# A change to a kernel

A Trainium2 kernel in Tile. Each change is traced through the code before it is run; then its result is given, and at the end why.

## The inputs

From the reference program:

~~~python
D_MODEL = 1024
BATCH = 1
SEQ = 512
DEPTH = 2
CTX_LEN = 256
GRID_W = 64
EPS = 1e-6
N_MOD = 9
D_FF = 2816
FNET_GROUPS = 4
FNET_GROUP_DIM = 128
FNET_DIM = FNET_GROUPS * FNET_GROUP_DIM
NA_HEADS = 8
NA_HEAD_DIM = 64
NA_DIM = NA_HEADS * NA_HEAD_DIM
NA_KH = 8
NA_KW = 16
AB_IN_DIM = FNET_DIM + 3 * NA_DIM
AB_OUT_DIM = FNET_DIM + NA_DIM
MLA_HEADS = 8
MLA_NOPE = 128
MLA_ROPE = 64
MLA_V = 128
MLA_Q_RANK = 384
MLA_KV_RANK = 128
MLA_IN_DIM = MLA_Q_RANK + MLA_KV_RANK + MLA_ROPE
ROPE_BASE = 10000.0
Q_BLOCK = 128
N_EVEN = (DEPTH + 1) // 2
N_ODD = DEPTH // 2
kernel_name = "hybrid_fnet_natten_mla_macaron_dit"
_drawn_inputs = setup_inputs
def setup_inputs(seed: int = 0) -> dict:
    key = jax.random.key(seed)
    ks = jax.random.split(key, 24)
    f32 = jnp.float32
    def nrm(k, shape, std):
        return jax.random.normal(k, shape, f32) * std
    return {
        "x": nrm(ks[0], (BATCH, SEQ, D_MODEL), 1.0),
        "c": nrm(ks[1], (BATCH, D_MODEL), 1.0),
        "ctx": nrm(ks[2], (BATCH, CTX_LEN, D_MODEL), 1.0),
        "c_ctx": nrm(ks[3], (D_MODEL,), 1.0),
        "ada_w": nrm(ks[4], (DEPTH, D_MODEL, N_MOD * D_MODEL), 0.5 * D_MODEL ** -0.5),
        "ada_b": nrm(ks[5], (DEPTH, N_MOD * D_MODEL), 0.02),
        "norm_g": 1.0 + nrm(ks[6], (DEPTH, 3, D_MODEL), 0.02),
        "ffn_w_gate": nrm(ks[7], (DEPTH, 2, D_MODEL, D_FF), D_MODEL ** -0.5),
        "ffn_w_up": nrm(ks[8], (DEPTH, 2, D_MODEL, D_FF), D_MODEL ** -0.5),
        "ffn_w_down": nrm(ks[9], (DEPTH, 2, D_FF, D_MODEL), D_FF ** -0.5),
        "ab_w_in": nrm(ks[10], (N_EVEN, D_MODEL, AB_IN_DIM), D_MODEL ** -0.5),
        "ab_rpb": nrm(ks[11], (N_EVEN, NA_HEADS, 2 * NA_KH - 1, 2 * NA_KW - 1), 0.1),
        "ab_w_out": nrm(ks[12], (N_EVEN, AB_OUT_DIM, D_MODEL), AB_OUT_DIM ** -0.5),
        "mla_w_in": nrm(ks[13], (N_ODD, D_MODEL, MLA_IN_DIM), D_MODEL ** -0.5),
        "mla_g_q": 1.0 + nrm(ks[14], (N_ODD, MLA_Q_RANK), 0.02),
        "mla_g_kv": 1.0 + nrm(ks[15], (N_ODD, MLA_KV_RANK), 0.02),
        "mla_w_uq": nrm(ks[16], (N_ODD, MLA_Q_RANK, MLA_HEADS * (MLA_NOPE + MLA_ROPE)), MLA_Q_RANK ** -0.5),
        "mla_w_uk": nrm(ks[17], (N_ODD, MLA_KV_RANK, MLA_HEADS * MLA_NOPE), MLA_KV_RANK ** -0.5),
        "mla_w_uv": nrm(ks[18], (N_ODD, MLA_KV_RANK, MLA_HEADS * MLA_V), MLA_KV_RANK ** -0.5),
        "mla_w_o": nrm(ks[19], (N_ODD, MLA_HEADS * MLA_V, D_MODEL), (MLA_HEADS * MLA_V) ** -0.5),
        "final_g": 1.0 + nrm(ks[20], (D_MODEL,), 0.02),
    }
def setup_inputs(seed=0):
    import zlib
    import numpy as np
    out = dict(_drawn_inputs(seed))
    spreads = {}
    factors = {'ctx': 2.76,
     'norm_g': 8.0,
     'ab_rpb': 8.0,
     'mla_g_q': 8.0,
     'mla_g_kv': 8.0,
     'final_g': 2.956}
    for name, (base, spread) in spreads.items():
        noise = np.random.default_rng([zlib.crc32(name.encode()), seed]).standard_normal(out[name].shape)
        drawn = base * np.exp(spread * noise) if base else spread * noise
        out[name] = __import__('jax').numpy.asarray(drawn.astype(out[name].dtype))
    for name, factor in factors.items():
        out[name] = (out[name] * factor).astype(out[name].dtype)
    return out
~~~

## The kernel

This version passes the check below. Parts that the changes do not touch are left out, as marked.

~~~python
from contextlib import ExitStack, contextmanager
import numpy as np
import concourse.bass as bass
import concourse.tile as tile
from concourse import mybir
from concourse.masks import make_identity
F32 = mybir.dt.float32
F32R = mybir.dt.float32r
AF = mybir.ActivationFunctionType
ALU = mybir.AluOpType
AX = mybir.AxisListType
P = 128
D = 1024
KD = D // P
SEQ = 512
CTX = 256
T = SEQ + CTX
FF = 2816
NF = FF // P
EPS = 1e-6
NEG = -1e30
LAT = (0, SEQ, 0)
CTXG = (SEQ, CTX, 1)
BOTH = (LAT, CTXG)
HALVES = ((0, 256, 0), (256, 256, 0))
NH = 260
NC = 130
def _program(tc, A, stages=None):
    nc = tc.nc
    es = ExitStack()
    PS = bass.MemoryType.PSUM
# ... lines 32 to 39 stand in the diff
    @contextmanager
    def psum_scope(**tags):
        with ExitStack() as st:
            old = dict(psum)
            for tag, bufs in tags.items():
                psum[tag] = pool("ps_" + tag, bufs, st, space=PS)
            yield
            psum.clear()
            psum.update(old)
    def bgt():
        return psum["bg"].tile([P, 1024], F32, name="bg")
    def smt(tag="sm"):
        return psum[tag].tile([P, 512], F32, name=tag)
    ident = const.tile([P, P], F32, name="ident")
    make_identity(nc, ident)
    ones = const.tile([P, P], F32, name="ones")
    nc.vector.memset(ones, 1.0)
    eps = const.tile([P, 1], F32, name="eps")
    nc.vector.memset(eps, EPS)
    def cload(name, shape):
        t = const.tile(shape, F32, name="c_" + name)
        nc.scalar.dma_start(t, A[name])
        return t
    cond = cload("cond", [P, KD, 2])
    adab = cload("ada_b", [P, 2, 9 * KD, 2])
    ng = cload("norm_g", [P, 6, KD, 2])
    fg = cload("final_g", [P, KD])
    gq = cload("mla_g_q", [P, 3])
# ... lines 68 to 78 stand in the diff
        nc.scalar.copy(onesel[:, v, :, v:v + 1], ones[:, 0:4].rearrange("p (a b) -> p a b", b=1))
    xk = []
    for k in range(KD):
        xk.append(const.tile([P, T], F32, name=f"x{k}"))
    def xload(k, g):
        sl = slice(g[0], g[0] + g[1])
        nc.sync.dma_start(xk[k][:, sl], A["xT"][k][:, sl])
    mod = [[const.tile([P, KD, 2], F32, name=f"mod{l}_{m}") for m in range(9)] for l in range(2)]
    amul = [[const.tile([P, KD, 2], F32, name=f"am{l}_{j}") for j in range(3)] for l in range(2)]
# ... lines 88 to 101 stand in the diff
            nc.vector.scalar_tensor_tensor(amul[l][j], mod[l][m], 1.0, ng[:, 3 * l + j],
# ... lines 103 to 156 stand in the diff
        for i, s in enumerate(srcs):
            if i == 0:
                nc.scalar.activation(acc[:, :n], s, AF.Square)
            else:
                sq = np_.tile([P, 512], F32, name="sq", bufs=2)
                nc.scalar.activation(sq[:, :n], s, AF.Square)
                adder.tensor_tensor(acc[:, :n], acc[:, :n], sq[:, :n], op=ALU.add)
        nt = n // P
        pst = smt(tag)
        for i in range(nt):
            nc.tensor.matmul(pst[:, i:i + 1], acc[:, i * P:(i + 1) * P], ones[:, 0:1], start=True, stop=True)
        st = tiny.tile([P, 12], F32, name="st")
        v, r, y = st[:, 0:nt], st[:, 4:4 + nt], st[:, 8:8 + nt]
        nc.vector.tensor_scalar(v, pst[:, 0:nt], 1.0 / dim, EPS, op0=ALU.mult, op1=ALU.add)
        nc.scalar.activation(r, pst[:, 0:nt], AF.Sqrt, scale=1.0 / dim, bias=eps)
        nc.vector.reciprocal(r, r)
        nc.vector.tensor_tensor(y, r, r, op=ALU.mult)
        nc.vector.tensor_tensor(y, y, v, op=ALU.mult)
        nc.vector.tensor_scalar(y, y, -0.5, 1.5, op0=ALU.mult, op1=ALU.add)
        nc.vector.tensor_tensor(r, r, y, op=ALU.mult)
        dg = np_.tile([P, 512], F32, name="dg", bufs=1)
        for i in range(nt):
            nc.vector.tensor_scalar(dg[:, i * P:(i + 1) * P], ident, st[:, 4 + i:5 + i], None, op0=ALU.mult)
        pb = smt(tag)
        nc.tensor.matmul(pb[:, :n], ones, dg[:, :n], start=True, stop=True)
        return pb
    def norm(l, j, groups, hh, hl, np_):
        a = amul[l][j]
        sh = mod[l][3 * j]
        def one(t0, n, v, tag):
            with tc.high_priority(offset=400):
                pb = rms_rows([xk[k][:, t0:t0 + n] for k in range(KD)], n, D, np_, nc.gpsimd, tag)
            for k in range(KD):
                s = slice(t0, t0 + n)
                tmp = np_.tile([P, 512], F32, name="tmp", bufs=2)
                nc.vector.scalar_tensor_tensor(tmp[:, :n], xk[k][:, s], a[:, k, v:v + 1], pb[:, :n],
                                               op0=ALU.mult, op1=ALU.mult)
                hi, lo = hx(hh, k, t0, n), hx(hl, k, t0, n)
                nc.scalar.activation(hi, tmp[:, :n], AF.Identity, bias=sh[:, k, v:v + 1])
                nc.vector.scalar_tensor_tensor(lo, tmp[:, :n], sh[:, k, v:v + 1], hi.bitcast(F32),
# ... lines 197 to 206 stand in the diff
            order = [(k, groups[0], b) for k in range(KD) for b in both]
            order += [(k, g, b) for g in groups[1:] for b in both for k in range(KD)]
# ... lines 209 to 226 stand in the diff
    def hpool(stack):
        hp = [pool(f"hp{g}", 1, stack) for g in range(2)]
        out = []
        for z in "hl":
            out.append([[hp[g].tile([P, n], F32R, name=f"h{z}{g}{k}") for k in range(KD)]
                        for g, n in enumerate((SEQ, CTX))])
# ... lines 233 to 304 stand in the diff
        st = ExitStack()
        ap = pool("ap", 4, st, side="right")
        vst = ExitStack()
        a_acts = []
        with ExitStack() as s1:
            np_ = pool("np", 1, s1)
            hh, hl = hpool(s1)
            norm(0, 1, BOTH, hh, hl, np_)
            with ExitStack() as s2:
                tb = pool("tb", 1, s2)
                ft = pool("ft", 1, s2)
                qp = pool("qp", 1, s2)
                cdh = tb.tile([P, 256], F32R, name="cdh")
                cdl = tb.tile([P, 256], F32R, name="cdl")
                cnh = tb.tile([P, 4, 2, NH], F32R, name="cnh")
# ... lines 320 to 336 stand in the diff
                    proj(p, w, hh, hl, BOTH, group_major)
                    return p
                def qk(c, which, pq=None):
                    if pq is None:
                        pq, = project([4 + 4 * which + c])
                    qh = qp.tile([P, T], F32R, name="qh")
                    ql = qp.tile([P, T], F32R, name="ql")
                    if which == 0:
                        nc.scalar.activation(qh, pq[:, :T], AF.Copy, scale=0.125)
                        nc.vector.scalar_tensor_tensor(ql, pq[:, :T], 0.125, qh.bitcast(F32),
                                                       op0=ALU.mult, op1=ALU.subtract)
                        for i, t in enumerate((qh, ql)):
# ... lines 349 to 356 left out
                def fourier(pu):
# ... lines 358 to 360 left out
                    ah = ap.tile([P, T], F32R, name="ah")
                    al = ap.tile([P, T], F32R, name="al")
                    for (base, nt, ch, cl, m, half) in ((0, 4, cnh, cnl, NH, 260), (SEQ, 2, cch, ccl, NC, 129)):
# ... lines 364 to 374 left out
                        for z in (1, 0):
                            for tt in range(nt):
                                cs = slice(tt * 256 + z * P, tt * 256 + (z + 1) * P)
# ... lines 378 to 382 left out
                        a32 = np_.tile([P, 512], F32, name="sq", bufs=2)
# ... lines 384 to 387 left out
                    a_acts.append((ah, al))
                for g in range(4):
                    pq = None
                    if g == 0:
                        pu, pq = project([0, 4], True)
                        tables()
                    else:
                        pu, = project([g])
                    fourier(pu)
                    qk(g, 0, pq)
                    qk(g, 1)
            vp = pool("vp", 1, vst, side="right")
            V = vp.tile([P, 6, 8, P], F32R, name="V")
            for half in range(2):
                wv = [wload(A["ab_v"][half, kk]) for kk in range(2)]
                for tp2 in range(3):
                    pv = smt()
# ... lines 405 to 414 stand in the diff
                        hs = slice(4 * half, 4 * half + 4)
                        split(V[:, tt, hs, 0:64], V[:, tt, hs, 64:128], src)
        return st, ap, a_acts, vst, V, dq, dk
    def na(state):
        st, ap, a_acts, vst, V, dq, dk = state
        gate = mod[0][5]
        with ExitStack() as s3:
            kp = pool("kp", 3, s3)
            np2 = pool("np2", 3, s3)
            pp = pool("pp", 2, s3)
            op = pool("op", 1, s3)
            lo_h, hi_h = slice(0, 64), slice(64, 128)
            def stacks(c, e):
                hs = slice(64 * e, 64 * e + 64)
# ... lines 429 to 536 left out
                ah = ap.tile([P, T], F32R, name="ah")
                al = ap.tile([P, T], F32R, name="al")
# ... lines 539 to 559 left out
    def mla():
        gate = mod[1][5]
        scale = 192.0 ** -0.5
        lo_h, hi_h = slice(0, 64), slice(64, 128)
        with ExitStack() as st:
# ... lines 565 to 586 left out
            with ExitStack() as s1:
# ... lines 588 to 601 left out
                pb = rms_rows(zq, SEQ, 384, np_, nc.gpsimd)
# ... lines 603 to 609 left out
                pr, = zproj([4], BOTH)
                zr = zp.tile([P, T], F32, name="zr")
                nc.scalar.copy(zr, pr[:, :T])
                for (t0, n, v) in BOTH:
                    s = slice(t0, t0 + n)
                    pb = rms_rows([kv32[:, s]], n, 128, np_)
                    nc.vector.scalar_tensor_tensor(kv32[:, s], kv32[:, s], gkv[:, 0:1], pb[:, :n],
                                                   op0=ALU.mult, op1=ALU.mult)
                split(kvh, kvl, kv32)
                kr32 = zp.tile([P, SEQ], F32, name="kr32")
                rope(kr32, zr[:, 0:SEQ], zp)
                split(krh[:, 0:SEQ], krl[:, 0:SEQ], kr32)
                split(krh[:, SEQ:T], krl[:, SEQ:T], zr[:, SEQ:T])
                ptk = bgt()
                for i in range(6):
                    nc.tensor.transpose(ptk[:, i * P:(i + 1) * P], kv32[:, i * P:(i + 1) * P], ident)
                split(cth.rearrange("p a b -> p (a b)"), ctl.rearrange("p a b -> p (a b)"), ptk[:, :T])
            qa = pool("qa", 1, st)
            bp = pool("bp", 2, st)
            up = pool("up", 2, st)
            qall = []
# ... lines 631 to 644 stand in the diff
                    for e in range(2):
                        es_ = slice(e * 512, (e + 1) * 512)
# ... lines 647 to 654 stand in the diff
                    rope(r32, zr_, qp)
                    qre = qa.tile([P, SEQ], F32R, name=f"qre{c}")
                    qro = qa.tile([P, SEQ], F32R, name=f"qro{c}")
                    nc.scalar.copy(qre[lo_h], r32[lo_h])
                    nc.scalar.copy(qro[hi_h], r32[hi_h])
                    nc.vector.tensor_tensor(qre[hi_h], r32[lo_h], qre[lo_h].bitcast(F32), op=ALU.subtract)
                    nc.vector.tensor_tensor(qro[lo_h], r32[hi_h], qro[hi_h].bitcast(F32), op=ALU.subtract)
# ... lines 662 to 671 stand in the diff
                    queries(c)
# ... lines 673 to 683 stand in the diff
                    qr = hi_h if e else lo_h
                    qs = qro if e else qre
                    ah = ap.tile([P, SEQ], F32R, name="ah")
                    al = ap.tile([P, SEQ], F32R, name="al")
                    for hb in range(2):
                        pTh = pp.tile([P, 6, 256], F32R, name="pTh")
                        pTl = pp.tile([P, 6, 256], F32R, name="pTl")
                        for b2 in range(2):
                            b = 2 * hb + b2
                            bs = slice(b * P, (b + 1) * P)
                            b2s = slice(b2 * P, (b2 + 1) * P)
                            qc = slice(e * 512 + b * P, e * 512 + (b + 1) * P)
                            ps = bgt()
                            for (t0, n, v) in BOTH:
                                s = slice(t0, t0 + n)
                                o = ps[:, s]
# ... lines 700 to 728 left out
                        cs = slice(e * P, (e + 1) * P)
# ... lines 730 to 734 left out
            for c in range(4):
                acts = attend(c)
                wts = [wload(A["mla_o"][2 * c + i]) for i in range(2)]
                if c < 3:
                    down(acts, wts, gate, (LAT,))
                else:
                    for hv in HALVES:
                        down(acts, wts, gate, (hv,))
    def final():
        with ExitStack() as st:
            np_ = pool("np", 1, st)
            fp = pool("fp", 4, st)
            for (t0, n, v) in HALVES:
                sl = slice(t0, t0 + n)
                pb = rms_rows([xk[k][:, sl] for k in range(KD)], n, D, np_, nc.gpsimd, "sm" if t0 else "nr")
                for k in range(KD):
                    o = fp.tile([P, 512], F32, name="o")
                    nc.vector.scalar_tensor_tensor(o[:, :n], xk[k][:, sl], fg[:, k:k + 1], pb[:, :n],
                                                   op0=ALU.mult, op1=ALU.mult)
                    nc.sync.dma_start(A["out"][k][:, sl], o[:, :n])
    if stages and stages[0] != "f0":
# ... lines 756 to 762 stand in the diff
                    for m in range(9):
                        for _ in gemv(l, m, gp):
                            pass
    todo = stages or ("f0", "m0", "f1", "f2", "m1", "f3")
# ... lines 767 to 773 stand in the diff
        with psum_scope(sm=2, ss=3, tps=2, po=1):
# ... lines 775 to 783 stand in the diff
            ffn(1, 1, (LAT,), HALVES)
        final()
    es.close()
def _perm(a):
    return a.reshape(8, 64, -1).transpose(1, 0, 2).reshape(512, -1)
def _tables():
    t = {}
    d = np.arange(128, dtype=np.float64)
    ang = 2 * np.pi * ((d[:, None] * d[None]) % 128) / 128
    t["t_cd"] = np.concatenate([np.cos(ang), np.sin(ang)], 1).astype(np.float32)
    tp = np.arange(512)
# ... lines 795 to 801 stand in the diff
    t["t_cc"] = cc.reshape(2, 128, 2 * NC).transpose(1, 0, 2).reshape(128, 4 * NC).astype(np.float32)
    half = 32
    inv = np.float32(10000.0) ** (-np.arange(0, half, 2, dtype=np.float32) / np.float32(half))
    row = (nat // 64).astype(np.float32)
    col = (nat % 64).astype(np.float32)
    ar = (row[:, None] * inv[None]).astype(np.float32)
    ac = (col[:, None] * inv[None]).astype(np.float32)
    ang = np.concatenate([ar, ar, ac, ac], 1).astype(np.float64)
    sgn = np.concatenate([-np.ones(16), np.ones(16), -np.ones(16), np.ones(16)])
    cos = np.cos(ang).T.astype(np.float32)
    sin = (np.sin(ang) * sgn).T.astype(np.float32)
# ... lines 813 to 815 left out
def _na_bias(rpb):
    out = np.full((8, 128, 2, 256), NEG, np.float32)
# ... lines 818 to 837 left out
def _layout(i):
    A = {}
# ... lines 840 to 872 left out
def kernel(**inputs):
# ... lines 874 to 877 left out
    A = {n: nc.dram_tensor("in_" + n, a.shape, F32, kind="ExternalInput").ap() for n, a in arrays.items()}
    A["out"] = nc.dram_tensor("out", (KD, P, SEQ), F32, kind="ExternalOutput").ap()
# ... lines 880 to 884 left out
~~~

## The check

Each version is built for the chip and then run in the instruction-level simulator with its race detector on. The run must end, and the outputs must be finite and agree with the reference within bounds. A version can fail by a data race, a semaphore race, a deadlock, NaN or inf, wrong values, a read of memory that it has not written, or a refusal by the build. The simulator fills memory that was never written with NaN and refuses most reads of bytes that still belong to an earlier tile. Tile gives a tile its slot at its first write; tiles of one tag take their slots in the order in which the code first writes them, while other ready work may be reordered; a deadlock over slots is found when the kernel is built.

## Change 1, to the kernel above

~~~diff
--- before.py
+++ after.py
@@ -32,8 +32,8 @@
     def pool(name, bufs, stack=es, **kw):
         return stack.enter_context(tc.tile_pool(name=name, bufs=bufs, **kw))
     const = pool("const", 1)
-    w32p = pool("w32p", 3)
-    wp = pool("wp", 4)
+    w32p = pool("w32p", 6)
+    wp = pool("wp", 8)
     dram = pool("dram", 1, space=bass.MemoryType.DRAM)
     tiny = pool("tiny", 6)
     psum = {}
@@ -68,11 +68,13 @@
     gkv = cload("mla_g_kv", [P, 1])
     sc = const.tile([P, KD, 2], F32, name="sc")
     nc.scalar.activation(sc, cond, AF.Silu)
-    sel = const.tile([P, KD, 4, 32], F32R, name="sel")
-    nc.vector.memset(sel.bitcast(F32), 0.0)
-    for q in range(4):
-        nc.scalar.copy(sel[:, :, q, 0:2], sc)
-        nc.vector.tensor_tensor(sel[:, :, q, 2:4], sc, sel[:, :, q, 0:2].bitcast(F32), op=ALU.subtract)
+    def make_sel(p):
+        sel = p.tile([P, KD, 4, 32], F32R, name="sel")
+        nc.vector.memset(sel.bitcast(F32), 0.0)
+        for q in range(4):
+            nc.scalar.copy(sel[:, :, q, 0:2], sc)
+            nc.vector.tensor_tensor(sel[:, :, q, 2:4], sc, sel[:, :, q, 0:2].bitcast(F32), op=ALU.subtract)
+        return sel
     onesel = const.tile([P, 2, 4, 32], F32R, name="onesel")
     nc.vector.memset(onesel.bitcast(F32), 0.0)
     for v in range(2):
@@ -88,14 +90,26 @@
     def split(hi, lo, src, eng=None):
         nc.scalar.copy(hi, src)
         (eng or nc.vector).tensor_tensor(lo, src, hi.bitcast(F32), op=ALU.subtract)
-    def wload(src, cols=1024, pool=None, ring=None):
-        pool = pool or wp
-        w = (ring or w32p).tile([P, 1024], F32, name="w32")
-        nc.sync.dma_start(w[:, :cols], src)
-        hi = pool.tile([P, 1024], F32R, name="whi", bufs=None if pool is wp else 2)
-        lo = pool.tile([P, 1024], F32R, name="wlo", bufs=None if pool is wp else 2)
-        split(hi[:, :cols], lo[:, :cols], w[:, :cols])
+    def wsplit(src, cols=512):
+        hi = wp.tile([P, 512], F32R, name="whi")
+        lo = wp.tile([P, 512], F32R, name="wlo")
+        split(hi[:, :cols], lo[:, :cols], src)
         return hi, lo
+    def wraw(src, ring=None):
+        w = (ring or w32p).tile([P, 512], F32, name="w32")
+        w = w[:, :src.shape[-1]]
+        nc.sync.dma_start(w, src)
+        return w
+    def wload(src, ring=None):
+        cols = src.shape[-1]
+        out = []
+        for c in range(0, cols, 512):
+            n = min(512, cols - c)
+            out.append(wsplit(wraw(src[:, c:c + n], ring), n))
+        return out
+    def wcols(w, c0, n=P):
+        t, o = divmod(c0, 512)
+        return [z[:, o:o + n] for z in w[t]]
     def mod_done(l, m):
         j, kind = divmod(m, 3)
         if kind == 1:
@@ -103,54 +117,69 @@
                                            op0=ALU.add, op1=ALU.mult)
         if kind == 2 and j != 1:
             nc.vector.tensor_scalar(mod[l][m], mod[l][m], 0.5, None, op0=ALU.mult)
-    def mod_spread(l, m, ps, ncol, tpool):
-        t = tpool.tile([P, 1024], F32, name="gt", bufs=1)
+    def mod_spread(l, m, ps, ncol, tpool, half=None):
+        cols = 1024 if half is None else 512
+        k0 = 4 * (half or 0)
+        ks = slice(k0, k0 + cols // P)
+        t = tpool.tile([P, cols], F32, name="gt", bufs=1)
         nc.vector.transpose(t, ps)
         tv = t.rearrange("p (n q j) -> p n q j", q=4, j=32)
         for q in range(4):
             r = slice(32 * q, 32 * q + 32)
-            o = mod[l][m][r]
-            nc.vector.tensor_tensor(o, tv[r, :, q, 0:2], adab[r, l, m * KD:(m + 1) * KD, :], op=ALU.add)
+            o = mod[l][m][r, ks]
+            nc.vector.tensor_tensor(o, tv[r, :, q, 0:2], adab[r, l, m * KD + ks.start:m * KD + ks.stop, :],
+                                    op=ALU.add)
             if ncol == 4:
                 nc.vector.tensor_tensor(o, o, tv[r, :, q, 2:4], op=ALU.add)
-        mod_done(l, m)
-    def gemv_first(tpool, ring):
+        if half != 0:
+            mod_done(l, m)
+    def gemv_first(sel, tpool, ring):
         for m in (1, 0):
             ps = bgt()
             for k in range(KD):
-                wh, wl = wload(A["ada_w"][0, k * P:(k + 1) * P, m * D:(m + 1) * D], ring=ring)
+                w = wload(A["ada_w"][0, k * P:(k + 1) * P, m * D:(m + 1) * D], ring=ring)
                 xload(k, LAT if m == 1 else CTXG)
                 st_ = sel[:, k].rearrange("p a b -> p (a b)")
                 for half in range(2):
                     c = slice(half * 512, (half + 1) * 512)
-                    nc.tensor.matmul(ps[:, c], st_, wh[:, c], start=(k == 0), stop=False)
-                    nc.tensor.matmul(ps[:, c], st_, wl[:, c], start=False, stop=(k == KD - 1))
+                    nc.tensor.matmul(ps[:, c], st_, w[half][0], start=(k == 0), stop=False)
+                    nc.tensor.matmul(ps[:, c], st_, w[half][1], start=False, stop=(k == KD - 1))
             mod_spread(0, m, ps, 4, tpool)
     def gemv(l, m, acc_pool):
-        acc = [acc_pool.tile([P, 1024], F32, name=f"gacc{v}", bufs=1) for v in range(2)]
-        for k in range(KD):
-            w = w32p.tile([P, 1024], F32, name="w32")
-            nc.sync.dma_start(w, A["ada_w"][l, k * P:(k + 1) * P, m * D:(m + 1) * D])
+        for half in range(2):
+            cols = slice(m * D + half * 512, m * D + (half + 1) * 512)
+            acc = [acc_pool.tile([P, 512], F32, name=f"gacc{v}", bufs=1) for v in range(2)]
+            for k in range(KD):
+                w = wraw(A["ada_w"][l, k * P:(k + 1) * P, cols])
+                for v in range(2):
+                    if k == 0:
+                        nc.vector.tensor_scalar(acc[v], w, sc[:, k, v:v + 1], None, op0=ALU.mult)
+                    else:
+                        nc.vector.scalar_tensor_tensor(acc[v], w, sc[:, k, v:v + 1], acc[v],
+                                                       op0=ALU.mult, op1=ALU.add)
+                if k < KD - 1:
+                    yield
+            ps = smt("nr")
             for v in range(2):
-                if k == 0:
-                    nc.vector.tensor_scalar(acc[v], w, sc[:, k, v:v + 1], None, op0=ALU.mult)
-                else:
-                    nc.vector.scalar_tensor_tensor(acc[v], w, sc[:, k, v:v + 1], acc[v],
-                                                   op0=ALU.mult, op1=ALU.add)
-            if k < KD - 1:
-                yield
-        ps = bgt()
-        for v in range(2):
-            hi = wp.tile([P, 1024], F32R, name="whi")
-            lo = wp.tile([P, 1024], F32R, name="wlo")
-            split(hi, lo, acc[v])
-            st_ = onesel[:, v].rearrange("p a b -> p (a b)")
-            for half in range(2):
-                c = slice(half * 512, (half + 1) * 512)
-                nc.tensor.matmul(ps[:, c], st_, hi[:, c], start=(v == 0), stop=False)
-                nc.tensor.matmul(ps[:, c], st_, lo[:, c], start=False, stop=(v == 1))
-        mod_spread(l, m, ps, 2, acc_pool)
-        yield
+                hi, lo = wsplit(acc[v])
+                st_ = onesel[:, v].rearrange("p a b -> p (a b)")
+                nc.tensor.matmul(ps, st_, hi, start=(v == 0), stop=False)
+                nc.tensor.matmul(ps, st_, lo, start=False, stop=(v == 1))
+            mod_spread(l, m, ps, 2, acc_pool, half)
+            yield
+    def gemv_pe(l, m, acc_pool, sel):
+        for half in range(2):
+            cols = slice(m * D + half * 512, m * D + (half + 1) * 512)
+            ps = smt("nr")
+            for k in range(KD):
+                (hi, lo), = wload(A["ada_w"][l, k * P:(k + 1) * P, cols])
+                st_ = sel[:, k].rearrange("p a b -> p (a b)")
+                nc.tensor.matmul(ps, st_, hi, start=(k == 0), stop=False)
+                nc.tensor.matmul(ps, st_, lo, start=False, stop=(k == KD - 1))
+                if k < KD - 1:
+                    yield
+            mod_spread(l, m, ps, 4, acc_pool, half)
+            yield
     def rms_rows(srcs, n, dim, np_, adder=None, tag="sm"):
         adder = adder or nc.vector
         acc = np_.tile([P, 512], F32, name="acc", bufs=2)
@@ -197,10 +226,10 @@
                                                op0=ALU.add, op1=ALU.subtract)
         for i, (t0, n, v) in enumerate(groups):
             one(t0, n, v, "sm" if i else "nr")
-    def mm3(out, whi, wlo, xhi, xlo, first=True, last=True):
-        nc.tensor.matmul(out, whi, xhi, start=first, stop=False)
-        nc.tensor.matmul(out, whi, xlo, start=False, stop=False)
-        nc.tensor.matmul(out, wlo, xhi, start=False, stop=last)
+    def mm3(out, whi, wlo, xhi, xlo, first=True, last=True, more=False):
+        nc.tensor.matmul(out, whi, xhi, start=first, stop=False, skip_group_check=more)
+        nc.tensor.matmul(out, whi, xlo, start=False, stop=False, skip_group_check=more)
+        nc.tensor.matmul(out, wlo, xhi, start=False, stop=last, skip_group_check=more)
     def proj(outs, wts, hh, hl, groups, group_major=False):
         both = list(zip(outs, wts))
         if group_major:
@@ -209,18 +238,16 @@
         else:
             order = [(k, g, b) for k in range(KD) for g in groups for b in both]
         for k, (t0, n, v), (ps, w) in order:
-            c = slice(k * P, (k + 1) * P)
-            mm3(ps[:, t0:t0 + n], w[0][:, c], w[1][:, c], hx(hh, k, t0, n), hx(hl, k, t0, n),
+            mm3(ps[:, t0:t0 + n], *wcols(w, k * P), hx(hh, k, t0, n), hx(hl, k, t0, n),
                 k == 0, k == KD - 1)
-    def down(acts, wts, gate, groups):
+    def down(acts, wts, gate, groups, ds=range(KD)):
         na = len(acts)
-        for d in range(KD):
-            c = slice(d * P, (d + 1) * P)
+        for d in ds:
             pd = [smt() for _ in groups]
             for p, (t0, n, v) in zip(pd, groups):
                 s = slice(t0, t0 + n)
                 for i in range(na):
-                    mm3(p[:, :n], wts[i][0][:, c], wts[i][1][:, c], acts[i][0][:, s], acts[i][1][:, s],
+                    mm3(p[:, :n], *wcols(wts[i], d * P), acts[i][0][:, s], acts[i][1][:, s],
                         i == 0, i == na - 1)
                 nc.vector.scalar_tensor_tensor(xk[d][:, s], p[:, :n], gate[:, d, v:v + 1], xk[d][:, s],
                                                op0=ALU.mult, op1=ALU.add)
@@ -233,72 +260,205 @@
         return out
     def hx(h, k, t0, n):
         return h[0][k][:, t0:t0 + n] if t0 < SEQ else h[1][k][:, t0 - SEQ:t0 - SEQ + n]
+    def wnorm(l, j, groups, nh, hp, cp, np_):
+        a = amul[l][j]
+        sh = mod[l][3 * j]
+        B = {nm: ([hp.tile([P, nh], F32R, name=f"{nm}h{k}") for k in range(4)], [None] * 4)
+             for nm in ("B11", "B21", "B22", "T1", "T2", "T3", "T4")}
+        raw = {}
+        def stage(name, k, kk, c0, c1, t0, v, pb, o=0):
+            if (name, k) not in raw:
+                raw[name, k] = (cp.tile([P, nh], F32, name="c") if name == "B21" else
+                                hp.tile([P, nh], F32, name=f"r{name}{k}"))
+            dst = raw[name, k][:, o:o + c1 - c0]
+            nc.vector.scalar_tensor_tensor(dst, xk[kk][:, c0:c1], a[:, kk, v:v + 1], pb[:, c0 - t0:c1 - t0],
+                                           op0=ALU.mult, op1=ALU.mult)
+            nc.scalar.activation(dst, dst, AF.Identity, bias=sh[:, kk, v:v + 1])
+        def block(name, k, src, home=None):
+            tag = f"r{home}{k}" if home else f"{name}l{k}"
+            B[name][1][k] = hp.tile([P, nh], F32R, name=f"{name}l{k}", tag=tag)
+            split(B[name][0][k], B[name][1][k], raw[src, k])
+        def sub(eng, k, dst, x, y):
+            eng.tensor_tensor(raw[dst, k], raw[x, k], raw[y, k], op=ALU.subtract)
+        def rms(t0, n, v, tag):
+            with tc.high_priority(offset=400):
+                return rms_rows([xk[k][:, t0:t0 + n] for k in range(KD)], n, D, np_, nc.gpsimd, tag)
+        (t0, n, v), (t1, n1, v1) = groups
+        pb = rms(t0, n, v, "nr")
+        for h, nm in enumerate(("B11", "B21")):
+            for k in range(4):
+                stage(nm, k, 4 * h + k, 0, nh, 0, v, pb)
+                block(nm, k, nm)
+        if n > nh:
+            for h, nm in enumerate(("B12", "B22")):
+                for k in range(4):
+                    stage(nm, k, 4 * h + k, nh, n, 0, v, pb)
+        pb = rms(t1, n1, v1, "sm")
+        for k in range(4):
+            stage("B12", k, k, t1, t1 + n1, t1, v1, pb, t1 - nh)
+            stage("B22", k, 4 + k, t1, t1 + n1, t1, v1, pb, t1 - nh)
+            block("B22", k, "B22")
+            sub(nc.vector, k, "B11", "B12", "B11")
+            sub(nc.gpsimd, k, "B12", "B22", "B12")
+            sub(nc.vector, k, "B22", "B22", "B11")
+            block("T1", k, "B11")
+        for k in range(4):
+            sub(nc.gpsimd, k, "B21", "B21", "B22")
+        for k in range(4):
+            block("T2", k, "B22", "B11")
+        for k in range(4):
+            block("T3", k, "B12", "B22")
+        for k in range(4):
+            block("T4", k, "B21", "B12")
+        return B
     def ffn(l, s, groups, parts, mods=(), first=False):
+        n_all = sum(g[1] for g in groups)
+        nh = n_all // 2
+        np2 = NF // 2
+        wi = 2 * l + s
+        gate = mod[l][6 * s + 2]
+        halves = (slice(0, nh), slice(nh, 2 * nh))
         with ExitStack() as st:
-            ap = pool("ap", 4, st, side="right")
-            np_ = pool("np", 1, st)
-            hh, hl = hpool(st)
             if first:
                 with ExitStack() as s0:
-                    gemv_first(pool("g0", 1, s0), pool("ring", 7, s0))
-            gp = pool("gp", 1, st)
-            tp = pool("tp", 2, st)
-            wx = pool("wx", 1, st)
-            norm(l, 2 * s, parts, hh, hl, np_)
-            wi = 2 * l + s
-            gate = mod[l][6 * s + 2]
+                    gemv_first(make_sel(pool("selp", 1, s0)), pool("g0", 1, s0), pool("ring", 14, s0))
+            ap = pool("ap", 4, st, side="right")
+            hp = pool("hp", 1, st)
+            sp = pool("sp", 2, st)
+            cp = pool("cp", 8, st)
+            with ExitStack() as s0:
+                B = wnorm(l, 2 * s, parts, nh, hp, cp, pool("np", 1, s0, side="right"))
+            gs = ExitStack()
+            if first:
+                sel = make_sel(pool("selp", 1, gs, side="right"))
+            gp = [pool("gp", 1, gs, side="right")]
             acts = {}
             def steps():
+                if first:
+                    yield from gemv_pe(l, 2, gp[0], sel)
+                    gs.close()
+                    gp[0] = pool("gp", 1, gs, side="right")
                 for (l_, m_) in mods:
-                    yield from gemv(l_, m_, gp)
+                    yield from gemv(l_, m_, gp[0])
             pump = steps()
-            n_step = -(-len(mods) * KD // (NF - 5))
-            def act(i, pg, pu, grps):
-                if i not in acts:
-                    acts[i] = (ap.tile([P, T], F32R, name="ah"), ap.tile([P, T], F32R, name="al"))
-                ah, al = acts[i]
-                t0 = grps[0][0]
-                n = sum(g[1] for g in grps)
-                sl = slice(t0, t0 + n)
-                sg = tp.tile([P, T], F32, name="sg")
-                nc.scalar.activation(sg[:, :n], pg[:, sl], AF.Silu)
-                a32 = tp.tile([P, T], F32, name="a32", bufs=1)
-                nc.vector.tensor_tensor(a32[:, :n], sg[:, :n], pu[:, sl], op=ALU.mult)
-                split(ah[:, sl], al[:, sl], a32[:, :n])
-            def gu(i, g, u, grps):
-                pg = bgt()
-                pu = bgt()
-                if i == 0:
-                    proj((pg, pu), (g, u), hh, hl, parts, True)
-                else:
-                    proj((pg,), (g,), hh, hl, grps)
-                    proj((pu,), (u,), hh, hl, grps)
-                act(i, pg, pu, grps)
-            def dw(i):
-                return wload(A["ffn_d"][wi, i])
-            e1, e2 = NF - 2, NF - 1
-            for i in range(NF - 1):
-                g = wload(A["ffn_gu"][wi, 0, i])
-                u = wload(A["ffn_gu"][wi, 1, i])
-                gu(i, g, u, groups if i < e1 else parts[:1])
-                if i > 2:
-                    for _ in range(n_step if i > 3 or not first else KD):
-                        next(pump, None)
-                if i % 2 == 1 and i >= 3:
-                    pr = (i - 3, i - 2)
-                    down([acts.pop(f) for f in pr], [dw(f) for f in pr], gate, groups)
-            w1 = (g, u)
-            w2 = (wload(A["ffn_gu"][wi, 0, e2], pool=wx), wload(A["ffn_gu"][wi, 1, e2], pool=wx))
-            gu(e2, *w2, parts[:1])
+            total = 2 * KD * (len(mods) + first)
+            rate = total / (14.0 * (np2 - 2))
+            done = [0.0]
+            def tick(n=1.0):
+                done[0] += n * rate
+                while done[0] >= 1:
+                    next(pump, None)
+                    done[0] -= 1
+            class Mat:
+                def __init__(self, kind, j, mate=None):
+                    self.kind, self.j, self.mate = kind, j, mate
+                    a11, a12 = self.load(0)
+                    self.src = {1: a11, 2: a12, 3: a12, 6: a11}
+                    self.xy = bgt()
+                    self.X, self.Y = self.xy[:, 0:nh], self.xy[:, 512:512 + nh]
+                    self.c, self.val, self.did = {}, {}, set()
+                def load(self, i):
+                    src = A["ffn_gu"][wi, self.kind, 2 * self.j + i]
+                    return [wraw(src[:, t * 512:(t + 1) * 512]) for t in range(2)]
+                def sums(self):
+                    a21, a22 = self.load(1)
+                    s1 = sp.tile([P, 512], F32, name="s")
+                    nc.gpsimd.tensor_tensor(s1, a21, a22, op=ALU.add)
+                    nc.gpsimd.tensor_tensor(a21, self.src[1], a21, op=ALU.subtract)
+                    self.src.update({4: a22, 5: s1, 7: a21})
+                def ctile(self):
+                    return cp.tile([P, nh], F32, name="c")
+                def product(self, p):
+                    if p == 5:
+                        self.sums()
+                    w = [wsplit(self.src[p])]
+                    if p == 5:
+                        nc.gpsimd.tensor_tensor(self.src[6], self.src[5], self.src[6], op=ALU.subtract)
+                    if {2, 5} <= self.did | {p} and p in (2, 5):
+                        nc.gpsimd.tensor_tensor(self.src[3], self.src[3], self.src[6], op=ALU.subtract)
+                    if p == 2:
+                        self.Z = smt()[:, 0:nh]
+                    out = {1: self.X, 5: self.Y, 2: self.Z if p == 2 else None, 6: self.X, 3: self.Y,
+                           7: self.X, 4: self.X}[p]
+                    hh, hl = B[{1: "B11", 2: "B21", 3: "B22", 4: "T4", 5: "T1", 6: "T2", 7: "T3"}[p]]
+                    for k in range(4):
+                        mm3(out, *wcols(w, k * P), hh[k], hl[k], k == 0 and p in (1, 2, 5), k == 3, p in (3, 4, 6, 7))
+                    self.did.add(p)
+                    if p in (1, 5, 6):
+                        self.c[p] = self.ctile()
+                        nc.scalar.copy(self.c[p], out)
+                    if p == 2:
+                        self.combine(0, 1, self.Z)
+                    if p in (3, 6) and {3, 6} <= self.did:
+                        self.combine(1, 6, self.Y)
+                    if p == 7:
+                        self.combine(3, 5, self.X)
+                    if p == 4:
+                        self.ready(2, self.X)
+                    tick()
+                def combine(self, q, p, ps):
+                    nc.vector.tensor_tensor(self.c[p], ps, self.c[p], op=ALU.add)
+                    self.ready(q, self.c[p])
+                def ready(self, q, v):
+                    if self.kind == 0:
+                        g = v if q != 2 else self.ctile()
+                        nc.scalar.activation(g, v, AF.Silu)
+                        self.val[q] = g
+                        return
+                    i = 2 * self.j + q // 2
+                    if i not in acts:
+                        acts[i] = (ap.tile([P, T], F32R, name="ah"), ap.tile([P, T], F32R, name="al"))
+                    ah, al = [t[:, halves[q % 2]] for t in acts[i]]
+                    a32 = self.mate.val[q]
+                    nc.vector.tensor_tensor(a32, a32, v, op=ALU.mult)
+                    split(ah, al, a32)
+            def dw(j):
+                out = [[], []]
+                for t in range(2):
+                    for e in range(2):
+                        out[e].append(wsplit(wraw(A["ffn_d"][wi, 2 * j + e][:, t * 512:(t + 1) * 512])))
+                return out
+            def pair(j):
+                return [acts[2 * j], acts[2 * j + 1]]
+            def D_(j):
+                down(pair(j), dw(j), gate, groups)
+                del acts[2 * j], acts[2 * j + 1]
+            g = Mat(0, 0)
+            u = Mat(1, 0, g)
+            for ps in ((1, 2), (5, 6, 3), (7,), (4,)):
+                for m in (g, u):
+                    for p in ps:
+                        m.product(p)
+            prev = None
+            for j in range(1, np2):
+                g = Mat(0, j)
+                g.product(1)
+                if prev:
+                    prev.product(4)
+                g.product(5)
+                g.product(2)
+                if first and j == 2:
+                    D_(0)
+                if j < np2 - 1 and not (first and j == 1):
+                    D_(j - 1)
+                for p in (6, 3, 7):
+                    g.product(p)
+                u = Mat(1, j, g)
+                u.product(1)
+                g.product(4)
+                for p in (5, 2, 6, 3, 7):
+                    u.product(p)
+                prev = u
             for _ in pump:
                 pass
-            pr = (e1 - 2, e1 - 1)
-            down([acts.pop(f) for f in pr], [dw(f) for f in pr], gate, groups)
-            dws = [dw(e1), dw(e2)]
-            down([acts[e1], acts[e2]], dws, gate, parts[:1])
-            gu(e1, *w1, parts[1:])
-            gu(e2, *w2, parts[1:])
-            down([acts[e1], acts[e2]], dws, gate, parts[1:])
+            gs.close()
+            ws = dw(np2 - 2)
+            down(pair(np2 - 2), ws, gate, parts[:1], range(0, 4))
+            u.product(4)
+            down(pair(np2 - 2), ws, gate, parts[:1], range(4, 8))
+            ws2 = dw(np2 - 1)
+            down(pair(np2 - 1), ws2, gate, parts[:1])
+            down(pair(np2 - 2) + pair(np2 - 1), ws + ws2, gate, parts[1:])
     def fnet():
         dq = [[dram.tile([P, T], F32, name=f"dq{c}_{i}") for i in range(2)] for c in range(4)]
         dk = [[dram.tile([P, T], F32, name=f"dk{c}_{i}") for i in range(2)] for c in range(4)]
@@ -320,17 +480,15 @@
                 cnl = tb.tile([P, 4, 2, NH], F32R, name="cnl")
                 cch = tb.tile([P, 2, 2, NC], F32R, name="cch")
                 ccl = tb.tile([P, 2, 2, NC], F32R, name="ccl")
-                def tload(hi, lo, src, cols):
-                    w = w32p.tile([P, 1024], F32, name="w32")
-                    nc.sync.dma_start(w[:, :cols], src)
-                    split(hi, lo, w[:, :cols], nc.gpsimd)
+                def tload(hi, lo, src):
+                    cols = src.shape[-1]
+                    for c in range(0, cols, 416):
+                        z = slice(c, min(c + 416, cols))
+                        split(hi[:, z], lo[:, z], wraw(src[:, z]), nc.gpsimd)
                 def tables():
-                    tload(cdh, cdl, A["t_cd"], 256)
-                    for tt in range(4):
-                        tload(cnh[:, tt].rearrange("p a b -> p (a b)"),
-                              cnl[:, tt].rearrange("p a b -> p (a b)"), A["t_cn"][tt], 2 * NH)
-                    tload(cch.rearrange("p t a b -> p (t a b)"), ccl.rearrange("p t a b -> p (t a b)"),
-                          A["t_cc"], 4 * NC)
+                    tload(cdh, cdl, A["t_cd"])
+                    tload(cnh.rearrange("p t a b -> p (t a b)"), cnl.rearrange("p t a b -> p (t a b)"), A["t_cn"])
+                    tload(cch.rearrange("p t a b -> p (t a b)"), ccl.rearrange("p t a b -> p (t a b)"), A["t_cc"])
                 def project(cs, group_major=False):
                     w = [wload(A["ab_in"][c]) for c in cs]
                     p = [bgt() for _ in cs]
@@ -405,10 +563,8 @@
                     for e in range(2):
                         tt = 2 * tp2 + e
                         for k in range(KD):
-                            wh, wl = wv[k // 4]
-                            cs = slice((k % 4) * 256, (k % 4 + 1) * 256)
                             mm3(pv[:, e * 256:(e + 1) * 256], hx(hh, k, tt * P, P), hx(hl, k, tt * P, P),
-                                wh[:, cs], wl[:, cs], k == 0, k == KD - 1)
+                                *wcols(wv[k // 4], (k % 4) * 256, 256), k == 0, k == KD - 1)
                     for e in range(2):
                         tt = 2 * tp2 + e
                         src = pv[:, e * 256:(e + 1) * 256].rearrange("p (h d) -> p h d", d=64)
@@ -631,14 +787,13 @@
             with ExitStack() as s2:
                 qp = pool("qp", 1, s2)
                 def queries(c):
-                    wk = wload(A["mla_ukv"][c][:, 0:256], 256)
-                    wn = wload(A["mla_uqn"][c], 768)
-                    wr_ = wload(A["mla_uqr"][c], 384)
+                    wk = wload(A["mla_ukv"][c][:, 0:256])
+                    wn = wload(A["mla_uqn"][c])
+                    wr_ = wload(A["mla_uqr"][c])
                     pq = bgt()
                     for e in range(2):
                         for k in range(3):
-                            cs = slice(k * 256 + e * P, k * 256 + (e + 1) * P)
-                            mm3(pq[:, e * 512:(e + 1) * 512], wn[0][:, cs], wn[1][:, cs], cqh[k], cql[k],
+                            mm3(pq[:, e * 512:(e + 1) * 512], *wcols(wn, k * 256 + e * P), cqh[k], cql[k],
                                 k == 0, k == 2)
                     qnh = qp.tile([P, 1024], F32R, name="qnh")
                     qnl = qp.tile([P, 1024], F32R, name="qnl")
@@ -647,8 +802,7 @@
                         split(qnh[:, es_], qnl[:, es_], pq[:, es_])
                     pr_ = smt()
                     for k in range(3):
-                        cs = slice(k * P, (k + 1) * P)
-                        mm3(pr_, wr_[0][:, cs], wr_[1][:, cs], cqh[k], cql[k], k == 0, k == 2)
+                        mm3(pr_, *wcols(wr_, k * P), cqh[k], cql[k], k == 0, k == 2)
                     zr_ = qp.tile([P, SEQ], F32, name="zr_")
                     nc.scalar.copy(zr_, pr_)
                     r32 = qp.tile([P, SEQ], F32, name="r32")
@@ -662,10 +816,9 @@
                     qph = qa.tile([P, 1024], F32R, name=f"qph{c}")
                     qpl = qa.tile([P, 1024], F32R, name=f"qpl{c}")
                     for e in range(2):
-                        cs = slice(e * P, (e + 1) * P)
                         es_ = slice(e * 512, (e + 1) * 512)
                         pqp = smt()
-                        mm3(pqp, wk[0][:, cs], wk[1][:, cs], qnh[:, es_], qnl[:, es_])
+                        mm3(pqp, *wcols(wk, e * P), qnh[:, es_], qnl[:, es_])
                         split(qph[:, es_], qpl[:, es_], pqp)
                     qall.append((qph, qpl, qre, qro))
                 for c in range(4):
@@ -673,11 +826,10 @@
             sq_.close()
             pp = pool("pp", 2, st)
             def attend(c):
-                w = w32p.tile([P, 1024], F32, name="w32")
-                nc.sync.dma_start(w[:, :256], A["mla_ukv"][c][:, 256:512])
+                w = wraw(A["mla_ukv"][c][:, 256:512])
                 uvh = up.tile([P, 256], F32R, name="uvh")
                 uvl = up.tile([P, 256], F32R, name="uvl")
-                split(uvh, uvl, w[:, :256])
+                split(uvh, uvl, w)
                 qph, qpl, qre, qro = qall[c]
                 out = []
                 for e in range(2):
@@ -756,7 +908,7 @@
         for k in range(KD):
             xload(k, LAT)
             xload(k, CTXG)
-        with ExitStack() as st, psum_scope(bg=2):
+        with ExitStack() as st, psum_scope(nr=2):
             gp = pool("gp", 1, st)
             for l in range(2):
                 if any(x in stages for x in (("m0", "f1"), ("f2", "m1", "f3"))[l]):
@@ -767,7 +919,7 @@
     main = dict(bg=2, sm=3, nr=1)
     with psum_scope(**main):
         if "f0" in todo:
-            ffn(0, 0, BOTH, BOTH, [(0, m) for m in range(2, 9)], first=True)
+            ffn(0, 0, BOTH, BOTH, [(0, m) for m in range(3, 9)], first=True)
         if "m0" in todo:
             state = fnet()
     if "m0" in todo:
@@ -775,9 +927,9 @@
             na(state)
     with psum_scope(**main):
         if "f1" in todo:
-            ffn(0, 1, BOTH, BOTH, [(1, m) for m in range(9)])
+            ffn(0, 1, BOTH, BOTH, [(1, m) for m in range(5)])
         if "f2" in todo:
-            ffn(1, 0, BOTH, BOTH)
+            ffn(1, 0, BOTH, BOTH, [(1, m) for m in range(5, 9)])
         if "m1" in todo:
             mla()
         if "f3" in todo:
@@ -795,7 +947,7 @@
     nat = (tp % 8) * 64 + tp // 8
     ang = 2 * np.pi * ((nat[:, None] * nat[None, :NH]) % 512) / 512
     cn = np.stack([np.cos(ang), np.sin(ang)], 1) / 256.0
-    t["t_cn"] = cn.reshape(4, 128, 2 * NH).astype(np.float32)
+    t["t_cn"] = cn.reshape(4, 128, 2 * NH).transpose(1, 0, 2).reshape(128, 8 * NH).astype(np.float32)
     n = np.arange(256)
     ang = 2 * np.pi * ((n[:, None] * np.arange(NC)[None]) % 256) / 256
     cc = np.stack([np.cos(ang), np.sin(ang)], 1) / np.sqrt(256.0 * 128.0)
~~~

### Trace

1. Hunks in order.
- `w32p` 3→6 bufs and `wp` 4→8 bufs, tiles halved to [P,512].
- `sel` moves into `make_sel(p)`.
- `wsplit`, `wraw`, `wload`, `wcols`: weights in 512-column pieces.
- `mod_spread` gains `half`. `gemv` works per half on PSUM tag `nr`, and `gemv_pe` is new.
- `mm3` gains `skip_group_check`. `proj` and `down` use `wcols`, and `down` gains `ds`.
- `wnorm` and `ffn`: Winograd product. Pools `hp`, `sp`, `cp`(8), `ap`(4), `selp`, `gp`; PSUM `bg`(2), `sm`(3).
- `tload` in 416-column pieces, `t_cn` re-laid; `wcols` in fnet and mla.
- The mods are redistributed over the ffn calls.

2. Algebra. In `wnorm`, rB11 becomes B12−B11 = T1. rB12 becomes B22−B12 = T3. rB22 becomes B22−T1 = T2. B21 becomes B21−T2, used as T4. The blocks B11, B21 and B22 are split before their raw tiles are overwritten.
- In `Mat`: S1 = a21+a22, S3 = a11−a21 (read before a11 is overwritten), S2 = S1−a11 into `src[6]`, S4 = a12−S2 into `src[3]`.
- S4 is written after p=2's `wsplit` in both orders. In order (1,2,5), p=2 sees {1,2} and p=5 sees both. In order (1,5,2), p=2 triggers it.
- X holds P1, then U2 = P1+P6, then U3, then U3+a22(B21−T2) = C21.
- C11 = Z+c[1]. C12 = Y(P5+P3)+c[6]. C22 = X(U3)+c[5], taken at p=7 before P4.
- This is the Winograd scheme, and `q//2`, `q%2` map row block and token half correctly.

3. PSUM groups. X lies at columns 0:nh (bank 0 of `xy`) and Y at 512:512+nh (bank 1), with nh = 384 or 256. Z has its own `sm` tile. `start` is set only for p = 1, 2, 5, one per bank. The Trainium skill, "PSUM — Partial Sum Buffer", states that the bits stay set after `last_mm` and that a synchronised read in mid-group is allowed. So p = 6, 7, 4, 3 add onto their partial sums. Each vector instruction has one PSUM input.

4. `wnorm` ranges. BOTH: nh=384, n=512. B12 and B22 get columns 0:128 from tokens 384:512, then offset 512−384=128 with 256 columns, 384 in all. HALVES: nh=256, `n > nh` is false, offset 0, `pb[:, 0:256]`. Every column is written. Tag reuse: T2l takes `rB11k` after T1 is split from it, T3l takes `rB22k` after T2, T4l takes `rB12k` after T3. The loop order gives no cycle.

5. Tag `c`, 8 slots. The four raw B21 tiles are released after T4.
- j=0: g.c1, u.c1, g.c5, g.c6, u.c5, u.c6, g's q2 tile. g.c1 and u.c1 die at u.p2, so the peak is below 8.
- Steady state: prev's q2 tile, g.c1, c5, c6, u.c1, g's q2, u.c5, u.c6. That is at most 8, and prev's q2 dies at `prev.product(4)`.

6. `bg`, 2 slots. `g_j.product(1)` needs `g_{j-1}.xy`, which was last read by Silu at its product(4). `u_j.product(1)` needs `u_{j-1}.xy`, freed at `prev.product(4)`, earlier in the code. Neither waits on later work.

7. Tag `w32`, 6 slots. At g.p5's `sums`: prev.a22 has just been split by `prev.product(4)`, so g holds 4. The gemv and `dw` tiles are transient, using the fifth and sixth slots. At `Mat(1, j)`: only g.a22 is left, plus u's 2. At j=0, group (1,2): g 2 and u 2 are held. g.p5 loads 2 more, giving 6, all in use.
- Can a pumped `wraw` then block? Ticks in f0: total = 16·7 = 112, rate = 112/126 = 0.889.
- The tick after g.p5 brings the sum to 5·0.889 = 4.44, so a step is pumped, which loads a seventh tile.
- Held at that point: g.a11, a12, a21, a22, u.a11, a12. g.a11 is released by the `wsplit` of g.p6, later in the code.
- That `wsplit` needs only a `whi`/`wlo` slot and the gpsimd subtraction. The pumped step's `whi` is earlier in tag order and waits on its own w32 tile.
- Tiles of one tag are first written in code order. So whi(p6) waits for whi(pumped), which waits for the DMA, which waits for a free `w32` slot.

8. Is any of the six released without a later `whi` write?
- g.a11 (now S2): last readers are the S4 subtraction and p6's split.
- g.a12 (S4): p3's split.
- g.a21: p7. g.a22: p4.
- u.a11 and u.a12: u's p5, p6 and p3.
- Every release needs a later `whi` first write. `s1` lives in `sp` and frees nothing in `w32p`.

9. Recount of the ticks. After g1: 0.889, no step. After g2: 1.778, one step, 0.778 left. After u1: 1.667, one step, 0.667 left. After u2: 1.556, one step, 0.556 left. After g5: 1.444, one step.
- This is the fourth `next` of `gemv_pe(0, 2, ...)`, k=3.
- It runs `(hi, lo), = wload(A["ada_w"][...])` with `ring=None`, so it uses `w32p` tag `w32` and then `wsplit` into `wp`.
- `load` names its tiles through the same `wraw`, so they share the tag.
- The cycle: DMA(k=3) → slot of g.a11 → split of g.p6 → first write of whi(k=3) → DMA(k=3).

10. A second closure, independent of `whi`: none is needed, but the same point in f1 differs. There `gemv` reads `w` with vector ops into `gacc` and writes no `whi` for k<7, so reordering would release the wait. The fault is specific to `first=True`. The steps after u1 and u2 use slots five and six and complete, and u.p5 later finds g.a11 and g.a12 freed.

11. Tag `ah`, 4 slots, f0. acts 0 and 1 come from j=0. D_(0) is skipped at j=1, and u_1 writes act 2. `prev.product(4)` at j=2 writes act 3 was the question: q=3 at u_1.p7 already makes act 3, so 4 are held. D_(0) and D_(1) at j=2 free them before u_2.p2. At the tail, pairs 9 and 10 hold 4 tiles, and `ws` plus `ws2` hold 8 `whi`, exactly `wp`'s count.

12. Mods order. f0's gate mod[0][2] needs 16 steps, about 18 ticks. D_(0) at j=2 comes after 14+13+4 ticks, so it is written in time. f2's gate mod[1][2] and `amul[1][0]` come from f1. mod[1][5..8] are drained in f2 before mla.

13. Other places. `t_cn` has 2080 columns = 5·416. `t_cc` has 520 = 416+104. `wcols(wn, k*256+e*P)` reaches 640, which is tile 1 offset 128 of 256 columns. SBUF in ffn: `hp` has 28+12+12 tiles of 1.5 KiB = 78 KiB, against 48 KiB before, while `wx` and `tp` go away. The total cannot be formed exactly. The right-side close order of `gs` stays last-in first-out.

14. Weighing. The slot cycle of steps 7–9 follows from code order on the tags `w32` and `whi` in f0 at j=0, so it holds on every schedule and would be found at the build. A space refusal is possible but not shown. The forecast is a deadlock over slots.

Verdict before the run: it deadlocks (chance of passing: 27 in 100).

### Result

The version deadlocked.

~~~text
DeadlockException: Deadlock detected!
Tile w32_900 (needed by I-901, InstDMACopy from kernel.py::101) is waiting for a slot of tag 'w32' (without tag= or offset=, a tile's tag is its name) of pool 'w32p' (bufs=6); all of that tag's slots are held by w32_760, w32_762, w32_765, w32_767, w32_873, w32_875.
If the tiles on a line above must be live at the same time, raise bufs= for their tag or give some of them another tag.
  line 1032, in kernel: with tile.TileContext(nc) as tc:
~~~

## Trying a fix

Steps 7 to 9 found this. The holders w32_760, 762, 765 and 767 are likely `g`'s and `u`'s first pieces at `j=0`. w32_873 and 875 are `g`'s second pieces. w32_900 is the `gemv_pe` piece pumped after `g.product(5)`. The same squeeze returns at `u.product(5)`.

~~~diff
--- before.py
+++ after.py
@@ -396,5 +396,6 @@
                     if p == 4:
                         self.ready(2, self.X)
-                    tick()
+                    if self.j or p != 5:
+                        tick()
                 def combine(self, q, p, ps):
                     nc.vector.tensor_tensor(self.c[p], ps, self.c[p], op=ALU.add)
~~~

No step is pumped while all six `w32` slots are held. After product 6, five are held, leaving one for a pumped piece; later blocks hold at most four after product 5. D_(0) still follows 29 ticks, about 25 steps, against the 16 that `mod[0][2]` needs. No space is added. The risk is a fault that this deadlock hid: the group check. Passing seems somewhat more likely than not. Chance of passing: 66 in 100.

The patched version passed the check.

The run confirms that `if self.j or p != 5:` cures the build's deadlock and that the space doubt was unfounded; the patched version was not run on a chip. The condition gives up two ticks in each `ffn` call, one after `g.product(5)` and one after `u.product(5)` at `j=0`, so a little pumping moves later. Neither omission was tested alone. The printed code shows no other tick in `ffn` at which all six `w32` slots are held.

## Why change 1 failed

The deciding rule comes from the check's description: tiles of one tag are first written in code order. The `whi` writes that would free a slot therefore queue behind the pumped `whi`, which needs the blocked DMA. Before the change `wload` split its `w32` tile at once and `gemv` read each of its own before any later `whi` write, so none had to outlive one.

On a chip. The build stops while the instructions are being ordered, so no program exists and nothing reaches a chip.

The trace in hindsight. Steps 7 to 9 decided it, and they hold.

Step 13 is false in "28+12+12 tiles of 1.5 KiB = 78 KiB". `B11l`, `B21l`, `B22l` and `T1l` have their own tags, so the count is 28+12+16 = 56 tiles, 84 KiB in f0.

Step 5 is false in "so the peak is below 8" if the raw B21 tiles are still held. With those four, `c5` and `c6` of both `g` and `u` fill exactly eight slots, which still suffices.

Step 10 missed a repeat. After `u.product(5)` at j=0 six tiles are held again, and the eighth tick (7.11) would pump another load into the same cycle. Its claim "specific to `first=True`" follows from the code but was not run.

The space doubt of step 14 is settled: the patched version leaves every pool as the change made it, and it passes.

To carry over. When a change keeps ring tiles alive across later work and interleaves a generator's loads from the same tag, count the live tiles at every `tick`. Where the count equals `bufs`, check whether any release can happen without a first write that is ordered behind the blocked load.
